# A change to a kernel

A Trainium2 kernel in Tile. Each change is traced through the code before it is run; then its result is given, and at the end why.

## The inputs

From the reference program:

~~~python
D_MODEL = 1024
BATCH = 1
SEQ = 256
DEPTH = 1
GRID_W = 64
CTX_LEN = 256
FNET_DIM = 512
FNET_GROUPS = 4
FNET_GROUP_DIM = FNET_DIM // FNET_GROUPS
HG_DIM = 512
HG_HEADS = 4
HG_HEAD_DIM = HG_DIM // HG_HEADS
HG_CHUNK = 16
D_FF = 2816
CONV_K = 3
N_MOD = 6
EPS = 1e-6
OFF_FNET = 0
OFF_Q = OFF_FNET + FNET_DIM
OFF_FF = OFF_Q + HG_DIM
OFF_FB = OFF_FF + HG_DIM
OFF_I = OFF_FB + HG_DIM
OFF_G = OFF_I + HG_DIM
OFF_GA = OFF_G + HG_DIM
OFF_GB = OFF_GA + D_MODEL
IN_DIM = OFF_GB + D_MODEL
N_MEM = 256
MIX_WIDTH = D_MODEL
POOL_WIDTH = MIX_WIDTH // 2
POOL_GROUPS = 4
POOL_GROUP_DIM = POOL_WIDTH // POOL_GROUPS
POOL_WINDOWS = (2, 4, 8, 16)
GLA_VALUE_WIDTH = MIX_WIDTH - POOL_WIDTH
GLA_KEY_WIDTH = GLA_VALUE_WIDTH // 2
GLA_HEADS = 4
GLA_DK = GLA_KEY_WIDTH // GLA_HEADS
GLA_DV = GLA_VALUE_WIDTH // GLA_HEADS
GLA_GATE_RANK = 16
GLA_GATE_NORMALIZER = 16.0
GLA_CHUNK = 64
OFF_Q_2 = POOL_WIDTH
OFF_K = OFF_Q_2 + GLA_KEY_WIDTH
OFF_V = OFF_K + GLA_KEY_WIDTH
def setup_inputs(seed=0):
    out = dict(first_inputs(seed))
    for name, value in second_inputs(seed + 1).items():
        if name != "x":
            out[name + "_2"] = value
    return out
def setup_inputs(seed=0):
    import zlib
    import numpy as np
    out = dict(_drawn_inputs(seed))
    spreads = {}
    factors = {'ctx': 3.802,
     'c_ctx': 3.253,
     'hg_lb': 8.0,
     'hg_onorm_g': 3.762,
     'ffn_conv_b': 7.614,
     'gk_b_2': 3.334,
     'gla_norm_w_2': 2.92,
     'norm_xattn_w_2': 8.0,
     'norm_mem_w_2': 6.968,
     'ffn_conv_b_2': 45.449,
     'norm_ffn_w_2': 8.0}
    for name, (base, spread) in spreads.items():
        noise = np.random.default_rng([zlib.crc32(name.encode()), seed]).standard_normal(out[name].shape)
        drawn = base * np.exp(spread * noise) if base else spread * noise
        out[name] = jnp.asarray(drawn.astype(out[name].dtype))
    for name, factor in factors.items():
        out[name] = (out[name] * factor).astype(out[name].dtype)
    return out
~~~

## The kernel

This version passes the check below. Parts that the changes do not touch are left out, as marked.

~~~python
# ... lines 1 to 3 stand in the diff
import numpy as np
import concourse.bass as bass
import concourse.tile as tile
from concourse import mybir
from concourse._compat import with_exitstack
F32 = mybir.dt.float32
F32R = mybir.dt.float32r
I8 = mybir.dt.uint8
AF = mybir.ActivationFunctionType
ALU = mybir.AluOpType
AX = mybir.AxisListType
P = 128
T = 256
D = 1024
KT = D // P
NH = 4
# ... lines 20 to 26 stand in the diff
VECS = {}
_n = 0
for _name, _w in (
    ("c", 8), ("cc", 8), ("hlb0", 4), ("hlb1", 4), ("n1g", 8), ("mng", 8), ("adab", 48),
    ("ong", 4), ("n2g", 8), ("fg", 8), ("cb1", 44), ("cw1", 44 * 9),
    ("nmg", 8), ("psc", 4), ("gkb", 2), ("gng", 1), ("nxg", 8), ("nfg", 8),
    ("cb2", 44), ("cw2", 44 * 3), ("nlg", 8),
):
    VECS[_name] = (_n, _w)
    _n += _w
NV = _n
NV0 = VECS["cb1"][0]
# ... lines 39 to 45 stand in the diff
            self.eng = eng
        def __getattr__(self, name):
            def call(*args, **kw):
                ins = getattr(self.eng, name)(*args, **kw)
                if ordered[0]:
# ... lines 51 to 57 stand in the diff
    wl_p = ctx.enter_context(tc.tile_pool(name="wlo", bufs=4))
    p8 = ctx.enter_context(tc.tile_pool(name="p8", bufs=9))
    p4 = ctx.enter_context(tc.tile_pool(name="p4", bufs=13))
    tmp = ctx.enter_context(tc.tile_pool(name="tmp", bufs=3))
    sm = ctx.enter_context(tc.tile_pool(name="sm", bufs=3))
    pa = ctx.enter_context(tc.tile_pool(name="pa", bufs=4, space=bass.MemoryType.PSUM))
    pb = ctx.enter_context(tc.tile_pool(name="pb", bufs=4, space=bass.MemoryType.PSUM))
    def bank(which="a"):
        if which == "a":
            return pa.tile([P, 512], F32, tag="a", name="psa")
        return pb.tile([P, 512], F32, tag="b", name="psb")
    def a8(name, shape=(P, KT, T), dt=F32):
        return p8.tile(list(shape), dt, tag="a8", name=name)
    def a4(name, shape=(P, NH, T), dt=F32):
        return p4.tile(list(shape), dt, tag="a4", name=name)
    def t2k(name, shape=(P, 512)):
        return tmp.tile(list(shape), F32, tag="t2", name=name, bufs=2)
    def t1k(name, shape=(P, T)):
        return tmp.tile(list(shape), F32, tag="t1", name=name, bufs=5)
    def halves(t, b, w):
        return t.rearrange("p (n two b) -> p n two b", two=2, b=b)[:, :, w, :]
    def cross(t, b, first=0):
        (_, parts), (d, _), (_, n) = t[:, first].ap[0], t.ap[1], t.ap[2]
        d = d if first == 0 else -d
        return bass.AP(t.tensor, t[:, first].offset, [list(t.ap[0]), [2 * b, n // (2 * b)], [d + b, 2], [1, b]])
    mem = a8("mem")
    vec = const.tile([P, NV], F32, name="vec")
    nc.scalar.dma_start(out=vec[:, 0:NV0], in_=a["vecs"][:, 0:NV0])
    def vc(name, i=0, n=None):
        o, w = VECS[name]
        n = w - i if n is None else n
        return vec[:, o + i:o + i + n]
    ident = const.tile([P, P], F32, name="ident")
# ... lines 91 to 97 stand in the diff
    masks = const.tile([P, 7, P], I8, name="masks")
# ... lines 99 to 120 stand in the diff
    nc.sync.dma_start(out=w[1], in_=a["wk"][0][:, 1024:])
    nc.sync.dma_start(out=sel, in_=a["sel"])
    nc.sync.dma_start(out=ident, in_=a["ident"])
    for i in (1, 2, 3):
        fetch("wk", i)
# ... lines 126 to 148 stand in the diff
        if next(turn) % 4 < deep:
            return a4("w" + kind, (P, 1024), F32R)
        pool = wh_p if kind == "h" else wl_p
        return pool.tile([P, 1024], F32R, tag="w" + kind, name="w" + kind)
    def take(name, chunk, k):
        n = where[name, chunk, k]
        split_to(n + AHEAD)
        return parts[n]
# ... lines 157 to 172 stand in the diff
                pass
    def weave(main, *sides):
        for n, _ in enumerate(main, 1):
            for side, every in sides:
                if n % every == 0:
                    next(side, None)
    def mm3(ps, lh, ll, rh, rl, start, stop, skip=False):
        te.matmul(ps, lhsT=lh, rhs=rh, start=start, stop=False, skip_group_check=skip)
        te.matmul(ps, lhsT=lh, rhs=rl, start=False, stop=False, skip_group_check=skip)
        te.matmul(ps, lhsT=ll, rhs=rh, start=False, stop=stop, skip_group_check=skip)
    def fm_tiles(name, chunks, kt, acts, evac, outer=False):
        per, i = 1024 // (kt * P), 0
        def part(ps, hi, lo, j, ah, al, k0, k1):
            for k in range(k0, k1):
                o = (j * kt + k) * P
                mm3(ps[:, :T], hi[:, o:o + P], lo[:, o:o + P], ah[:, k, :], al[:, k, :], k == 0, k == kt - 1)
        if outer:
            (ah, al), = acts
            n = 2 if per == 1 else 1
            todo = [(bank(), *take(name, c, p), j) for c in chunks[:n] for p in range(2) for j in range(per)]
            for k in range(kt):
                for ps, hi, lo, j in todo:
                    part(ps, hi, lo, j, ah, al, k, k + 1)
                yield
            for ps, hi, lo, j in todo:
                evac(i, ps[:, :T])
                i += 1
            chunks = chunks[n:]
        for c in chunks:
            for p in range(2):
                hi, lo = take(name, c, p)
                for j in range(per):
                    for n, (ah, al) in enumerate(acts):
                        ps = bank()
                        part(ps, hi, lo, j, ah, al, 0, kt)
                        evac(i, ps[:, :T]) if len(acts) == 1 else evac(i, n, ps[:, :T])
                        yield
                    i += 1
    def tm_tiles(name, chunks, acts, evac):
        banks = [bank() for _ in range(2 * len(acts))]
        k = 0
        for c in chunks:
            for p in range(2):
                hi, lo = take(name, c, p)
                for kk in range(2):
                    rh, rl = hi[:, kk * 512:(kk + 1) * 512], lo[:, kk * 512:(kk + 1) * 512]
                    for j, ps in enumerate(banks):
                        ah, al = acts[j // 2]
# ... lines 221 to 226 left out
                    yield
        for j, ps in enumerate(banks):
            evac(j, ps)
    def rstd_tm(accs, n, width):
        ps = bank("b")
        for j in range(n):
            for i, acc in enumerate(accs):
                te.matmul(ps[:, j:j + 1], lhsT=acc[:, j * P:(j + 1) * P], rhs=ones[:, 0:1],
                          start=i == 0, stop=i == len(accs) - 1)
        return rsqrt(ps, n, width)
    def rsqrt(ps, n, width):
        r = sm.tile([P, 8], F32, tag="rs", name="rs")
        v.tensor_scalar(out=r[:, :n], in0=ps[:, :n], scalar1=1.0 / width, scalar2=EPS, op0=ALU.mult, op1=ALU.add)
        q = sm.tile([P, 8], F32, tag="rq", name="rq")
        g.tensor_tensor(out=q[:, :n], in0=r[:, :n], in1=nhalf[:, :n], op=ALU.pow)
        return q
    def spread(q, cols, ps):
        for i, j in enumerate(cols):
            dg = sm.tile([P, P], F32, tag="dg", name="dg")
            v.tensor_scalar(out=dg, in0=ident, scalar1=q[:, j:j + 1], scalar2=None, op0=ALU.mult)
            te.matmul(ps[:, i * P:(i + 1) * P], lhsT=ones, rhs=dg, start=True, stop=True)
    class Sq:
        def __init__(self):
# ... lines 250 to 256 stand in the diff
            s.activation(out=q, in_=xt, func=AF.Square)
            if k == KT - 1:
                self.accs.append(q)
            else:
# ... lines 261 to 272 stand in the diff
    def hilo4(name):
        return a4(name + "h", dt=F32R), a4(name + "l", dt=F32R)
# ... lines 275 to 291 stand in the diff
                          start=i == 0, stop=i == n - 1, tile_position=(0, 32 * j))
            if i % 2 and i < n - 1:
                yield
        e = t2k("adae")
        s.copy(e, ps)
        yield
        pm = bank()
        m, nb = (8, 4) if n == 8 else (2, 2)
        for i in range(4):
            te.matmul(pm[:, m * i:m * i + m], lhsT=e[:, i * P:(i + 1) * P], rhs=sel[:, 0:8] if n == 8 else sel[:, 8:10],
                      start=True, stop=True)
        pv = pm[:, 0:4 * m].rearrange("p (i j w) -> p j i w", i=4, j=nb)
        c = slice(2 * first, 2 * first + 4 * nb)
        for w, dst in enumerate((mx, mc)[:2 if first == 0 else 1]):
# ... lines 306 to 315 stand in the diff
        spread(q, (0, 1), ps)
        r = sm.tile([P, T], F32, tag="rb", name=name, bufs=1)
        s.copy(r, ps[:, :T])
        return q, r
    lb = const.tile([P, 4], F32, name="lb")
    omlb = const.tile([P, 4], F32, name="omlb")
    mxl = const.tile([P, 4], F32, name="l0")
    v.tensor_tensor(out=mxl, in0=vc("hlb0"), in1=vc("hlb1"), op=ALU.max)
    e0 = const.tile([P, 8], F32, name="l1")
    v.tensor_tensor(out=e0[:, 0:4], in0=vc("hlb0"), in1=mxl, op=ALU.subtract)
    v.tensor_tensor(out=e0[:, 4:8], in0=vc("hlb1"), in1=mxl, op=ALU.subtract)
    e1 = const.tile([P, 8], F32, name="l2")
    s.activation(out=e1, in_=e0, func=AF.Exp)
    e2 = const.tile([P, 4], F32, name="l3")
    v.tensor_tensor(out=e2, in0=e1[:, 0:4], in1=e1[:, 4:8], op=ALU.add)
    e3 = const.tile([P, 4], F32, name="l4")
    v.reciprocal(e3, e2)
    v.tensor_tensor(out=lb, in0=e1[:, 0:4], in1=e3, op=ALU.mult)
    v.tensor_scalar(out=omlb, in0=lb, scalar1=-1.0, scalar2=1.0, op0=ALU.mult, op1=ALU.add)
    mems = hilo8("mem")
    split_to(0)
    for k in range(KT):
        gain_split_k(mem, vc("mng", k, 1), mems, k)
    kT = a8("kT")
    vM = a8("vM", (P, 2, D))
    qm, rm = [], []
    waiting = []
    def k_evac(i, ps):
        if i == 0:
            mem_sq = Sq()
            for k in range(KT):
                mem_sq.add(mem[:, k, :], k)
            waiting.append(mem_sq)
        if i == 2:
            q, r = rstd_both(waiting.pop(0), "rm")
            qm.append(q)
            rm.append(r)
        waiting.append((i, ps))
        while rm and waiting:
            i, ps = waiting.pop(0)
            v.tensor_tensor(out=kT[:, i, :], in0=ps, in1=rm[0], op=ALU.mult)
    def mem_values(half):
        return tm_tiles("wv", (2 * half, 2 * half + 1), [mems],
                        lambda j, ps: s.activation(out=vM[:, j, half * 512:(half + 1) * 512], in_=ps, func=AF.Copy,
                                                   scale=qm[0][:, j:j + 1]))
    hx, hc = [], []
    psx = bank("b")
    def stats(i, src):
        sq = Sq()
        for k in range(KT):
            sq.add(src[:, k, :], k)
        yield
        q = rstd_tm(sq.accs, 2, D)
# ... lines 369 to 392 stand in the diff
    keys, values, values2 = fm_tiles("wk", (0, 1, 2, 3), KT, [mems], k_evac), mem_values(0), mem_values(1)
    blocks, x_stats, c_stats = ada(0, 8, "b"), stats(0, x), stats(1, cx)
    step(keys, 3)
    nc.sync.dma_start(out=x, in_=a["xT"])
    fetch("wv", 1)
    fetch_ada(2)
    fetch("wv", 2)
    fetch_ada(3)
    step(keys, 2)
    v.memset(cs, 0.0)
    for i, nm in enumerate(("c", "cc")):
        sg = sm.tile([P, 8], F32, tag="csg", name="csg")
        s.activation(out=sg, in_=vc(nm), func=AF.Sigmoid)
        v.tensor_tensor(out=cs[:, :, i], in0=sg, in1=vc(nm), op=ALU.mult)
    step(keys)
    for gen, n in ((blocks, 1), (keys, 3), (values, 2), (blocks, 1), (values, 2),
                   (x_stats, 1), (values, 3), (x_stats, 1), (values, 2), (x_stats, 1), (blocks, 1)):
        step(gen, n)
    nc.sync.dma_start(out=cx, in_=a["ctxT"])
    fetch("wv", 3)
# ... lines 413 to 419 stand in the diff
    for gen, n in ((blocks, 1), (values2, 1), (c_stats, 1), (x_normed, 2)):
        step(gen, n)
    split_to(q_piece + 2)
    step(x_normed, 2)
    split_to(q_piece + 3)
    for gen, n in ((values2, 3), (x_normed, 4)):
        step(gen, n)
    tc.keep_in_program_order(nc.sync.dma_start(out=vec[:, NV0:], in_=a["vecs"][:, NV0:]))
    level = sm.tile([P, P], F32, tag="dg", name="level")
    tc.keep_in_program_order(nc.sync.dma_start(out=level, in_=a["level"]))
    for li, b in enumerate(LEVELS):
        g.tensor_scalar(out=masks[:, li, :], in0=level, scalar1=float(b), scalar2=None, op0=ALU.is_equal)
    ada_rest, ada_last = itertools.chain(ada(8, 8, "b"), ada(16, 4)), ada(20, 4)
    Q = a4("Q")
    def silu_evac(dst):
        def evac(i, ps):
            sg = t1k("sg")
            s.activation(out=sg, in_=ps, func=AF.Sigmoid)
            v.tensor_tensor(out=dst[:, i, :], in0=ps, in1=sg, op=ALU.mult)
        return evac
    queries = fm_tiles("wi", (2, 3), KT, [hx], silu_evac(Q), outer=True)
    step(queries, 8)
    step(c_normed, 8)
    run(queries)
    ordered[0] = False
    Fg, Kg = [a4("Fg", (P, 2, 2, T)) for _ in range(2)], [a4("Kg", (P, 2, 2, T)) for _ in range(2)]
    Cg, Lg = [a4("Cg", (P, 2, 2, T)) for _ in range(2)], [a4("Lg", (P, 2, 2, T)) for _ in range(2)]
    def gate_evac(d):
        def evac(h, n, ps):
            f, k = ((Fg, Kg), (Cg, Lg))[n]
            f, k = f[h // 2][:, d, h % 2, :], k[h // 2][:, d, h % 2, :]
            sg = t1k("sg")
            s.activation(out=sg, in_=ps, func=AF.Sigmoid)
            v.tensor_scalar(out=f, in0=sg, scalar1=omlb[:, h:h + 1], scalar2=lb[:, h:h + 1],
                            op0=ALU.mult, op1=ALU.add)
            v.tensor_scalar(out=k, in0=f, scalar1=-1.0, scalar2=1.0, op0=ALU.mult, op1=ALU.add)
        return evac
    weave(itertools.chain(fm_tiles("wi", (4, 5), KT, [hx, hc], gate_evac(0)),
                          fm_tiles("wi", (6, 7), KT, [hx, hc], gate_evac(1))),
          (ada_rest, 2))
    V = a8("V", (P, 4, 512))
    run(tm_tiles("wiv", (0, 1), [hx, hc], lambda j, ps: s.copy(V[:, j, :], ps)))
    rows = []
    def hgrn():
        S0 = a4("S0", (P, 2, NH, P))
        for d in range(2):
            E = a4("E")
            for h in range(NH):
# ... lines 468 to 478 stand in the diff
            Et = a4("Et", (P, 2, NH, P))
            for j in range(2):
                ps = bank("b")
                for h in range(NH):
                    te.transpose(ps[:, h * P:(h + 1) * P], E[:, h, j * P:(j + 1) * P], ident)
                s.copy(Et[:, j], ps.rearrange("p (h d) -> p h d", h=NH))
            ps = bank("b")
# ... lines 486 to 489 left out
            s.copy(S0[:, d], ps.rearrange("p (h d) -> p h d", h=NH))
            yield
        QG = [a4("QG", (P, 2, 2, T)) for _ in range(2)]
        KS = a4("KS")
        for hp in range(2):
            hs = slice(2 * hp, 2 * hp + 2)
            for d in range(2):
                v.tensor_tensor(out=QG[hp][:, 1 - d], in0=Q[:, hs], in1=Fg[hp][:, d], op=ALU.mult)
            v.tensor_tensor(out=KS[:, hs], in0=Kg[hp][:, 0], in1=Kg[hp][:, 1], op=ALU.add)
        Ad = a4("Ad", (P, NH, 2, P))
        At = a4("At", (P, NH, 2, P))
        for hp in range(2):
            ps = bank("b").rearrange("p (h j t) -> p h j t", h=2, j=2)
# ... lines 503 to 556 left out
        for h in range(NH):
            o = o_ps[h // 2][:, (h % 2) * T:(h % 2) * T + T]
            hs = slice(h * P, (h + 1) * P)
# ... lines 560 to 566 left out
    def readout(rows, ng, gate, hi, lo):
        sq = a4("rosq")
# ... lines 569 to 612 left out
    weave(itertools.chain(
# ... lines 614 to 617 left out
        fm_tiles("wi", (8, 9), KT, [hx], silu_evac(G)),
        fourier()), (recur, 2), (ada_rest, 5))
    run(ada_rest)
    run(recur)
# ... lines 622 to 624 left out
    readout(rows, lambda h: vc("ong", h, 1), G, lambda h: ybs[0][:, h, :], lambda h: ybs[1][:, h, :])
    mh, ml = hilo8("m")
    def gb_evac(i, ps):
        t = t1k("gbt")
        v.tensor_tensor(out=t, in0=ps, in1=GB[:, i, :], op=ALU.mult)
        v.tensor_tensor(out=t, in0=t, in1=GA[:, i, :], op=ALU.add)
        split(t, mh[:, i, :], ml[:, i, :])
    run(fm_tiles("wb", (0, 1), NH, [ybs], gb_evac))
    x1 = a8("x1")
    sq1 = Sq()
    def res_evac(dst, src, gain, after):
        def evac(i, ps):
            if gain is None:
                v.tensor_tensor(out=dst[:, i, :], in0=ps, in1=src[:, i, :], op=ALU.add)
            else:
                v.scalar_tensor_tensor(out=dst[:, i, :], in0=ps, scalar=gain(i), in1=src[:, i, :],
                                       op0=ALU.mult, op1=ALU.add)
# ... lines 642 to 681 stand in the diff
                o = i * P
                te.matmul(dn[i], lhsT=dh[:, o:o + P], rhs=gh, start=j == 0 and i % 2 == 0, stop=False,
                          skip_group_check=True)
# ... lines 685 to 703 stand in the diff
            return vc("cw1", f * 9 + i, 1)
# ... lines 705 to 735 stand in the diff
    gm2, pw = gp[:, 0], gp[:, 1]
    nc.sync.dma_start(out=gm2, in_=a["pool1"])
# ... lines 738 to 744 stand in the diff
    g.tensor_tensor(out=qr[:, 0:2], in0=q1[:, 0:2], in1=nhalf[:, 0:2], op=ALU.pow)
    v.tensor_tensor(out=q1[:, 2:4], in0=qr[:, 0:2], in1=qr[:, 0:2], op=ALU.mult)
    v.tensor_tensor(out=q1[:, 2:4], in0=ps[:, :, 1], in1=q1[:, 2:4], op=ALU.mult)
    v.tensor_scalar(out=q1[:, 2:4], in0=q1[:, 2:4], scalar1=1.0 / D, scalar2=EPS, op0=ALU.mult, op1=ALU.add)
# ... lines 749 to 779 stand in the diff
    yg = a4("yg", (P, 1024))[:, 0:512]
    for i in range(2):
        v.tensor_scalar(out=yg[:, i * T:(i + 1) * T], in0=ps[:, i * T:(i + 1) * T], scalar1=vc("gkb", i, 1), scalar2=None,
                        op0=ALU.add)
    tt = a4("yt", (P, 1024))
    t1, t2 = tt[:, 0:512], tt[:, 512:1024]
    s.activation(out=t1, in_=yg, func=AF.Abs)
    s.activation(out=t1, in_=t1, func=AF.Exp, scale=-1.0)
    s.activation(out=t1, in_=t1, func=AF.Ln, bias=1.0)
    v.scalar_tensor_tensor(out=t1, in0=yg, scalar=0.0, in1=t1, op0=ALU.min, op1=ALU.subtract)
    s.activation(out=t1, in_=t1, func=AF.Tanh, scale=1.0 / 32.0)
    v.tensor_scalar(out=t2, in0=t1, scalar1=-1.0, scalar2=1.0, op0=ALU.mult, op1=ALU.add)
    v.reciprocal(yg, t2)
    GT = a4("GT", (P, 4 * T))
    Gd = GT[:, 0:2 * T].rearrange("p (i t) -> p i t", i=2)
    v.scalar_tensor_tensor(out=Gd.rearrange("p i t -> p (i t)"), in0=t1, scalar=1.0, in1=yg, op0=ALU.add, op1=ALU.mult)
    V2, P2, R2 = a4("V2", (P, 2, 512)), a4("P2", (P, 2, 512)), a4("R2")
    rows = []
    def gla(Tg):
        QG = a4("QG", (P, 2, 2, T))
        KG = a4("KG", (P, 1024))[:, 0:512].rearrange("p (i t) -> p i t", i=2)
# ... lines 801 to 818 left out
        for li, b in enumerate(LEVELS):
# ... lines 820 to 827 left out
            dst = A2.rearrange("p i j r (n two b) -> p (i j r) n two b", two=2, b=b)[:, :, :, 1, :]
            src = ps.rearrange("p i j (r n b) -> p (i j r) n b", r=2, b=b)
# ... lines 830 to 845 left out
        ps = bank("b").rearrange("p (i r t) -> p i r t", i=2, r=2)
# ... lines 847 to 851 left out
        for h in range(NH):
            i, r = h // 2, h % 2
            o = o_ps[h // 2][:, (h % 2) * T:(h % 2) * T + T]
            hs = slice(h * P, (h + 1) * P)
# ... lines 856 to 882 left out
        tm_tiles("wv2", (0, 1), [(xh, xl)],
                 lambda j, ps: s.activation(out=V2[:, j, :], in_=ps, func=AF.Copy, scale=q2[:, j:j + 1])),
        tm_tiles("wp2", (0, 1), [(xh, xl)],
                 lambda j, ps: s.activation(out=P2[:, j, :], in_=ps, func=AF.Copy, scale=q2[:, j:j + 1])),
        fm_tiles("wr2", (0, 1), KT, [(xh, xl)], r2_evac),
# ... lines 888 to 890 left out
    x3 = a8("x3")
# ... lines 892 to 894 left out
    _, r3 = rstd_both(sq3, "r3")
    qT = a8("qT")
    ch, cl = hilo8("c")
    def attend(h):
        ps = bank("b").rearrange("p (j m) -> p j m", j=2)
# ... lines 900 to 905 left out
        nm = sm.tile([P, 2], F32, tag="snm", name="snm")
        v.tensor_scalar(out=nm, in0=m, scalar1=-0.0625, scalar2=None, op0=ALU.mult)
        e = t2k("pe", (P, 2, T))
        sums = sm.tile([P, 2], F32, tag="ssum", name="ssum")
        for j in range(2):
            s.activation(out=e[:, j, :], in_=ps[:, j, :], func=AF.Exp, scale=0.0625, bias=nm[:, j:j + 1],
                         accum_out=sums[:, j:j + 1])
        ri = sm.tile([P, 2], F32, tag="sri", name="sri")
        v.reciprocal(ri, sums)
        for j in range(2):
            v.tensor_scalar(out=e[:, j, :], in0=e[:, j, :], scalar1=ri[:, j:j + 1], scalar2=None, op0=ALU.mult)
        pt = bank("b").rearrange("p (k t) -> p k t", k=2)
# ... lines 918 to 922 left out
        for d in range(2):
            po = bank("b")
# ... lines 925 to 927 left out
            split(po[:, :T], ch[:, 2 * h + d, :], cl[:, 2 * h + d, :])
    def q_evac(i, ps):
        v.tensor_tensor(out=qT[:, i, :], in0=ps, in1=r3, op=ALU.mult)
        if i % 2 == 1:
# ... lines 932 to 959 stand in the diff
    s.copy(r5, ps5[:, :T])
    for k in (0, 6, 1, 2, 7, 3, 4, 5):
        if k < 6:
            v.tensor_tensor(out=y[:, k, :], in0=y[:, k, :], in1=ps5[:, :T], op=ALU.mult)
# ... lines 964 to 971 left out
def _fm(w):
    k, n = w.shape
    kt, nt = k // P, n // P
    per = CH // (kt * P)
    t = w.reshape(kt, P, nt // per, per, P).transpose(2, 1, 3, 0, 4)
    return _c(t.reshape(nt // per, P, CH))
# ... lines 978 to 981 left out
def _up(w):
    t = w.reshape(KT, P, 2, NF, P).transpose(3, 1, 2, 0, 4)
# ... lines 984 to 1022 left out
def layout(i):
    i = {k: np.asarray(v) for k, v in i.items()}
    w_in, w2 = i["w_in"][0], i["w_in_2"][0]
    cols = {
# ... lines 1027 to 1036 left out
    wg = np.zeros((D, P), np.float32)
# ... lines 1038 to 1069 left out
~~~

## The check

Each version is built for the chip and then run in the instruction-level simulator with its race detector on. The run must end, and the outputs must be finite and agree with the reference within bounds. A version can fail by a data race, a semaphore race, a deadlock, NaN or inf, wrong values, a read of memory that it has not written, or a refusal by the build. The simulator fills memory that was never written with NaN and refuses most reads of bytes that still belong to an earlier tile. Tile gives a tile its slot at its first write; tiles of one tag take their slots in the order in which the code first writes them, while other ready work may be reordered; a deadlock over slots is found when the kernel is built.

## Change 1, to the kernel above

~~~diff
--- before.py
+++ after.py
@@ -1,3 +1,4 @@
+import functools
 import itertools
 import math
 from contextlib import ExitStack
@@ -20,7 +21,7 @@
 FF = 2816
 NF = FF // P
 CH = 2048
-LAG = 2
+LAG = 3
 AHEAD = 2
 EPS = 1e-6
 LEVELS = (1, 2, 4, 8, 16, 32, 64)
@@ -39,7 +40,6 @@
 @with_exitstack
 def model(ctx: ExitStack, tc: tile.TileContext, a: dict, out: bass.AP):
     nc = tc.nc
-    g = nc.gpsimd
     ordered = [True]
     class Engine:
         def __init__(self, eng):
@@ -51,7 +51,7 @@
                     tc.keep_in_program_order(ins)
                 return ins
             return call
-    v, s, te = Engine(nc.vector), Engine(nc.scalar), Engine(nc.tensor)
+    v, s, te, g = Engine(nc.vector), Engine(nc.scalar), Engine(nc.tensor), Engine(nc.gpsimd)
     const = ctx.enter_context(tc.tile_pool(name="const", bufs=1))
     wr_p = ctx.enter_context(tc.tile_pool(name="wraw", bufs=6))
     wh_p = ctx.enter_context(tc.tile_pool(name="whi", bufs=4))
@@ -91,7 +91,7 @@
     sel = const.tile([P, 10], F32, name="sel")
     ones = const.tile([P, P], F32, name="ones")
     v.memset(ones, 1.0)
-    zero = const.tile([P, T], F32, name="zero")
+    zero = const.tile([P, 1], F32, name="zero")
     v.memset(zero, 0.0)
     nhalf = const.tile([P, 8], F32, name="nhalf")
     v.memset(nhalf, -0.5)
@@ -99,22 +99,20 @@
     x = a8("x")
     cx = a8("cx")
     fetched = {}
-    def raw_chunk(name, i, n=2, place=None):
-        if (name, i) in fetched:
-            return fetched.pop((name, i))
-        ws = []
-        for k in range(n):
-            w = place() if place else wr_p.tile([P, 1024], F32, tag="wr", name="wr")
-            nc.sync.dma_start(out=w, in_=a[name][i][:, k * 1024:(k + 1) * 1024])
-            ws.append(w)
-        return ws
-    def fetch(name, i):
-        fetched[name, i] = raw_chunk(name, i)
+    def raw(name, i, k, place=None):
+        if (name, i, k) in fetched:
+            return fetched.pop((name, i, k))
+        w = place() if place else wr_p.tile([P, 1024], F32, tag="wr", name="wr")
+        nc.sync.dma_start(out=w, in_=a[name][i][:, k * 1024:(k + 1) * 1024])
+        return w
+    def fetch(name, i, place=None):
+        for k in range(2):
+            fetched[name, i, k] = raw(name, i, k, place)
     def fetch_ada(nb):
         for r in range(2):
-            fetched["ada", nb * 2 + r] = raw_chunk("ada", nb * 2 + r, place=lambda: a4("ada", (P, 1024)))
+            fetch("ada", nb * 2 + r, lambda: a4("ada", (P, 1024)))
     w = [wr_p.tile([P, 1024], F32, tag="wr", name="wr") for _ in range(2)]
-    fetched["wk", 0] = w
+    fetched["wk", 0, 0], fetched["wk", 0, 1] = w
     nc.sync.dma_start(out=w[0], in_=a["wk"][0][:, 0:1024])
     for k in range(0, KT, 2):
         nc.sync.dma_start(out=mem[:, k:k + 2, :], in_=a["memT"][:, k:k + 2, :])
@@ -126,23 +124,23 @@
     fetch_ada(0)
     fetch("wv", 0)
     fetch_ada(1)
-    def fm_plan(name, chunks, n=2, deep=0):
-        return [(name, c, k, deep, v) for c in chunks for k in range(n)]
-    def ffn_plan(up, down, lo_up, lo_dn):
+    def fm_plan(name, chunks, n=2, deep=0, eng=v):
+        return [(name, c, k, deep, eng) for c in chunks for k in range(n)]
+    def ffn_plan(up, down, lo_up, lo_dn, first=()):
         p = []
         for j in range(NF + LAG):
             if j < NF:
-                p += [(up, j, k, 2, lo_up[k]) for k in range(2)]
-            if j >= LAG and (j - LAG) % 2 == 0:
-                p += [(down, (j - LAG) // 2, k, 2, lo_dn[k]) for k in range(2)]
+                p += [(up, j, k, 2, first[j][k] if j < len(first) else lo_up[k]) for k in range(2)]
+            if j >= LAG:
+                p.append((down, (j - LAG) // 2, (j - LAG) % 2, 2, lo_dn))
         return p
     plan = (
         fm_plan("wk", range(4)) + fm_plan("wv", range(4)) + fm_plan("wi", (2, 3), deep=4) + fm_plan("wi", (4, 5, 6, 7)) + fm_plan("wiv", (0, 1))
         + fm_plan("wi", (10, 11, 12, 13, 14, 15, 16, 17, 8, 9, 0, 1)) + fm_plan("wa", (0, 1)) + fm_plan("wb", (0, 1))
-        + fm_plan("wo", range(4)) + ffn_plan("up1", "dn1", (v, g), (g, g)) + fm_plan("wg", (0,), 1)
-        + fm_plan("wqk", (0, 1)) + fm_plan("wv2", (0, 1)) + fm_plan("wp2", (0, 1)) + fm_plan("wr2", (0, 1))
+        + fm_plan("wo", range(4)) + ffn_plan("up1", "dn1", (v, g), g, ((v, v), (g, g))) + fm_plan("wqk", (0, 1), deep=2, eng=g)
+        + fm_plan("wg", (0,), 1, eng=g) + fm_plan("wv2", (0, 1)) + fm_plan("wp2", (0, 1)) + fm_plan("wr2", (0, 1))
         + fm_plan("wo2", range(4)) + fm_plan("wq", range(4)) + fm_plan("wxo", range(4))
-        + ffn_plan("up2", "dn2", (v, v), (v, v)))
+        + ffn_plan("up2", "dn2", (v, v), v))
     where = {p[:3]: i for i, p in enumerate(plan)}
     parts, turn = [], itertools.count()
     def part_tile(kind, deep):
@@ -157,16 +155,11 @@
     def split_to(n):
         while len(parts) <= min(n, len(plan) - 1):
             nm, c, kk, deep, eng = plan[len(parts)]
-            w = raw_chunk(nm, c, 1 if nm == "wg" else 2) if kk == 0 else rest.pop()
-            if kk == 0 and len(w) == 2:
-                rest.append(w[1])
-            if kk == 0:
-                w = w[0]
+            w = raw(nm, c, kk)
             hi, lo = part_tile("h", deep), part_tile("l", deep)
             s.activation(out=hi, in_=w, func=AF.Copy)
             eng.tensor_tensor(out=lo, in0=w, in1=hi.bitcast(F32), op=ALU.subtract)
             parts.append((hi, lo))
-    rest = []
     def run(*gens):
         for gen in gens:
             for _ in gen:
@@ -250,7 +243,7 @@
             self.accs = []
         def add(self, xt, k):
             if not self.accs:
-                self.accs.append(sm.tile([P, T], F32, tag="sqa", name="sqa", bufs=2))
+                self.accs.append(sm.tile([P, T], F32, tag="sqa", name="sqa", bufs=1))
                 s.activation(out=self.accs[0], in_=xt, func=AF.Square)
                 return
             q = t1k("sq")
@@ -261,12 +254,15 @@
                 v.tensor_tensor(out=self.accs[0], in0=self.accs[0], in1=q, op=ALU.add)
     class SqSum:
         def __init__(self, cols, n):
-            self.ps, self.cols, self.n = bank(), cols, n
-        def add(self, xt, k):
-            q = t1k("sq")
-            s.activation(out=q, in_=xt, func=AF.Square)
+            self.cols, self.n, self.q = cols, n, {}
+        def square(self, xt, k):
+            self.q[k] = t1k("sq")
+            s.activation(out=self.q[k], in_=xt, func=AF.Square)
+        def add(self, k):
+            if k == 0:
+                self.ps = bank("b")
             for j in range(2):
-                te.matmul(self.ps[:, j * self.n:(j + 1) * self.n], lhsT=q[:, j * P:(j + 1) * P], rhs=self.cols(k),
+                te.matmul(self.ps[:, j * self.n:(j + 1) * self.n], lhsT=self.q[k][:, j * P:(j + 1) * P], rhs=self.cols(k),
                           start=k == 0 and j == 0, stop=k == KT - 1, skip_group_check=True)
     def hilo8(name):
         return a8(name + "h", dt=F32R), a8(name + "l", dt=F32R)
@@ -275,17 +271,13 @@
     def split(src, hi, lo):
         s.activation(out=hi, in_=src, func=AF.Copy)
         v.tensor_tensor(out=lo, in0=src, in1=hi.bitcast(F32), op=ALU.subtract)
-    def mod_split(t, shift, hs, k):
-        s.activation(out=hs[0][:, k, :], in_=t, func=AF.Identity, bias=shift)
-        v.scalar_tensor_tensor(out=hs[1][:, k, :], in0=t, scalar=shift, in1=hs[0][:, k, :].bitcast(F32),
-                               op0=ALU.add, op1=ALU.subtract)
     cs = const.tile([P, 8, 32], F32, name="cs")
     mx = const.tile([P, 48], F32, name="mx")
     mc = const.tile([P, 16], F32, name="mc")
     def ada(first, n, which="a"):
         ps = bank(which)
         for i in range(n):
-            w = raw_chunk("ada", first + i)
+            w = [raw("ada", first + i, k) for k in range(2)]
             for j in range(4):
                 k = i if n == 8 else i + 4 * (j // 2)
                 te.matmul(ps[32 * j:32 * j + 32, :], lhsT=cs[:, k, :], rhs=w[j // 2][:, j % 2 * 512:j % 2 * 512 + 512],
@@ -306,10 +298,14 @@
             v.tensor_tensor(out=dst[:, c].rearrange("p (j i) -> p j i", j=nb), in0=pv[:, :, :, w],
                             in1=vc("adab", 2 * first, 4 * nb).rearrange("p (j i) -> p j i", j=nb), op=ALU.add)
         yield
-    def gain_split_k(src, gain, hs, k):
+    def gain_hi(src, gain, hs, k):
         s.activation(out=hs[0][:, k, :], in_=src[:, k, :], func=AF.Copy, scale=gain)
+    def gain_lo(src, gain, hs, k):
         v.scalar_tensor_tensor(out=hs[1][:, k, :], in0=src[:, k, :], scalar=gain,
                                in1=hs[0][:, k, :].bitcast(F32), op0=ALU.mult, op1=ALU.subtract)
+    def gain_split_k(src, gain, hs, k):
+        gain_hi(src, gain, hs, k)
+        gain_lo(src, gain, hs, k)
     def rstd_both(sq, name):
         q = rstd_tm(sq.accs, 2, D)
         ps = bank("b")
@@ -369,24 +365,27 @@
         yield
         spread(q, (0, 1), psx[:, i * T:(i + 1) * T])
         yield
-    def normed(i, src, m, hs):
+    def normed(src, r, gain, shift, hs, splits={}):
+        t = {}
+        def scale(k):
+            t[k] = t1k("xn")
+            v.scalar_tensor_tensor(out=t[k], in0=src[:, k, :], scalar=gain[:, k:k + 1], in1=r[:, :T], op0=ALU.mult, op1=ALU.mult)
+        scale(0)
+        scale(1)
+        for k in range(KT):
+            s.activation(out=hs[0][:, k, :], in_=t[k], func=AF.Identity, bias=shift[:, k:k + 1])
+            if k + 2 < KT:
+                scale(k + 2)
+            v.scalar_tensor_tensor(out=hs[1][:, k, :], in0=t[k], scalar=shift[:, k:k + 1],
+                                   in1=hs[0][:, k, :].bitcast(F32), op0=ALU.add, op1=ALU.subtract)
+            if k in splits:
+                split_to(splits[k])
+            yield
+    def first_normed(i, src, m, hs):
         hs += hilo8("h")
         aa = const.tile([P, 8], F32, name="a1%d" % i)
         v.scalar_tensor_tensor(out=aa, in0=m[:, 8:16], scalar=1.0, in1=vc("n1g"), op0=ALU.add, op1=ALU.mult)
-        t = {}
-        def scale(k):
-            t[k] = t1k("xn")
-            v.scalar_tensor_tensor(out=t[k], in0=src[:, k, :], scalar=aa[:, k:k + 1], in1=psx[:, i * T:(i + 1) * T],
-                                   op0=ALU.mult, op1=ALU.mult)
-        scale(0)
-        scale(1)
-        for k in range(KT):
-            s.activation(out=hs[0][:, k, :], in_=t[k], func=AF.Identity, bias=m[:, k:k + 1])
-            if k + 2 < KT:
-                scale(k + 2)
-            v.scalar_tensor_tensor(out=hs[1][:, k, :], in0=t[k], scalar=m[:, k:k + 1],
-                                   in1=hs[0][:, k, :].bitcast(F32), op0=ALU.add, op1=ALU.subtract)
-            yield
+        yield from normed(src, psx[:, i * T:(i + 1) * T], aa, m, hs)
     def step(gen, n=1):
         for _ in range(n):
             next(gen, None)
@@ -413,7 +412,7 @@
     for gen, n in ((values2, 4), (c_stats, 1)):
         step(gen, n)
     q_piece = where["wi", 2, 0]
-    x_normed, c_normed = normed(0, x, mx, hx), normed(1, cx, mc, hc)
+    x_normed, c_normed = first_normed(0, x, mx, hx), first_normed(1, cx, mc, hc)
     for gen, n in ((blocks, 1), (values2, 1), (c_stats, 1)):
         step(gen, n)
     split_to(q_piece + 1)
@@ -468,11 +467,11 @@
                 fx = Cg[h // 2][:, d, h % 2, :]
                 if d == 0:
                     v.memset(E[:, h, T - 1:T], 1.0)
-                    v.tensor_tensor_scan(E[:, h, 0:T - 1][:, ::-1], fx[:, 1:T][:, ::-1], zero[:, 0:T - 1],
+                    v.tensor_tensor_scan(E[:, h, 0:T - 1][:, ::-1], fx[:, 1:T][:, ::-1], zero.to_broadcast([P, T - 1]),
                                          1.0, ALU.mult, ALU.add)
                 else:
                     v.memset(E[:, h, 0:1], 1.0)
-                    v.tensor_tensor_scan(E[:, h, 1:T], fx[:, 0:T - 1], zero[:, 0:T - 1], 1.0, ALU.mult, ALU.add)
+                    v.tensor_tensor_scan(E[:, h, 1:T], fx[:, 0:T - 1], zero.to_broadcast([P, T - 1]), 1.0, ALU.mult, ALU.add)
             for hp in range(2):
                 e = E[:, 2 * hp:2 * hp + 2, :]
                 v.tensor_tensor(out=e, in0=e, in1=Lg[hp][:, d], op=ALU.mult)
@@ -642,40 +641,53 @@
             for f in after:
                 f(dst[:, i, :], i)
         return evac
-    run(fm_tiles("wo", (0, 1, 2, 3), KT, [(mh, ml)], res_evac(x1, x, lambda i: mx[:, 16 + i:17 + i], [sq1.add]), outer=True))
-    run(ada_last)
+    outs = fm_tiles("wo", (0, 1, 2, 3), KT, [(mh, ml)], res_evac(x1, x, lambda i: mx[:, 16 + i:17 + i], [sq1.add]), outer=True)
+    step(outs, 10)
+    split_to(where["up1", 0, 1])
+    ordered[0] = True
     a2 = const.tile([P, 8], F32, name="a2")
     v.scalar_tensor_tensor(out=a2, in0=mx[:, 32:40], scalar=1.0, in1=vc("n2g"), op0=ALU.add, op1=ALU.mult)
+    run(outs)
+    step(ada_last)
     q1 = rstd_tm(sq1.accs, 2, D)
+    step(ada_last)
     ps1 = bank("b")
     spread(q1, (0, 1), ps1)
-    fh, fl = hilo8("f")
-    for k in range(KT):
-        t = t1k("nt")
-        v.scalar_tensor_tensor(out=t, in0=x1[:, k, :], scalar=a2[:, k:k + 1], in1=ps1[:, :T], op0=ALU.mult, op1=ALU.mult)
-        mod_split(t, mx[:, 24 + k:25 + k], (fh, fl), k)
-    def ffn(up, down, ah, al, conv, dst, src, gain, after, end=()):
+    fs = hilo8("f")
+    normed1 = normed(x1, ps1, a2, mx[:, 24:32], fs, {1: where["up1", 1, 0], 3: where["up1", 1, 1]})
+    step(normed1)
+    run(ada_last, normed1)
+    fh, fl = fs
+    def ffn(up, down, ah, al, conv, ready):
         dps = [bank("b") for _ in range(4)]
         dn = [dps[i // 2][:, (i % 2) * T:(i % 2) * T + T] for i in range(KT)]
-        def up_pairs(js):
-            todo = [(bank(), *take(up, j, w), w * NF + j) for j in js for w in range(2)]
-            todo = [todo] if js[0] == 0 else [todo[:1], todo[1:]]
-            z = []
-            for tiles in todo:
+        todo = []
+        def up_pair(j):
+            tiles = [(bank(), *take(up, j, w)) for w in range(2)]
+            for some in [tiles] if j == 0 else [tiles[:1], tiles[1:]]:
                 for k in range(KT):
-                    for ps, hi, lo, f in tiles:
+                    for ps, hi, lo in some:
                         mm3(ps[:, :T], hi[:, k * P:(k + 1) * P], lo[:, k * P:(k + 1) * P], ah[:, k, :], al[:, k, :],
                             k == 0, k == KT - 1)
-                z += [conv(ps[:, :T], f) for ps, hi, lo, f in tiles]
-            gs = []
-            for z0, z1 in zip(z[0::2], z[1::2]):
-                s.activation(out=z0, in_=z0, func=AF.Silu)
-                v.tensor_tensor(out=z0, in0=z0, in1=z1, op=ALU.mult)
-                gh = tmp.tile([P, T], F32R, tag="gh", name="gh")
-                gl = tmp.tile([P, T], F32R, tag="gl", name="gl")
-                split(z0, gh, gl)
-                gs.append((gh, gl))
-            return gs
+            (z0, taps0), (z1, taps1) = [conv(ps[:, :T], w * NF + j) for w, (ps, _, _) in enumerate(tiles)]
+            for n, (tap0, tap1) in enumerate(zip(taps0, taps1)):
+                if n == 1:
+                    low_parts()
+                tap0()
+                tap1()
+            n = where[up, 0, 0]
+            split_to(where[up, j + 2, 1] + (j + 2 >= LAG) if j + 2 < NF else len(parts) + 2)
+            gh = tmp.tile([P, T], F32R, tag="gh", name="gh", bufs=4)
+            gl = tmp.tile([P, T], F32R, tag="gl", name="gl", bufs=4)
+            s.activation(out=z0, in_=z0, func=AF.Silu)
+            v.tensor_tensor(out=z0, in0=z0, in1=z1, op=ALU.mult)
+            s.activation(out=gh, in_=z0, func=AF.Copy)
+            todo.append((gl, z0, gh))
+            return gh, gl
+        def low_parts():
+            while todo:
+                gl, z, gh = todo.pop()
+                v.tensor_tensor(out=gl, in0=z, in1=gh.bitcast(F32), op=ALU.subtract)
         def down_part(j, gh, gl):
             dh, dl = take(down, j // 2, j % 2)
             for i in range(KT):
@@ -685,19 +697,19 @@
                 te.matmul(dn[i], lhsT=dh[:, o:o + P], rhs=gl, start=False, stop=False, skip_group_check=True)
                 te.matmul(dn[i], lhsT=dl[:, o:o + P], rhs=gh, start=False, stop=j == NF - 1 and i % 2 == 1,
                           skip_group_check=True)
+                yield i
         gs = []
         for j in range(NF):
-            gs += up_pairs((j,))
+            gs.append(up_pair(j))
             if j >= LAG:
-                down_part(j - LAG, *gs[j - LAG])
-        for j in range(NF - LAG, NF):
-            down_part(j, *gs[j])
-        ev = res_evac(dst, src, gain, after)
-        for i in range(KT):
-            ev(i, dn[i])
-        for f in end:
-            for i in range(KT):
-                f(dst[:, i, :], i)
+                run(down_part(j - LAG, *gs[j - LAG]))
+        low_parts()
+        for j in range(NF - LAG, NF - 1):
+            run(down_part(j, *gs[j]))
+        for i in down_part(NF - 1, *gs[-1]):
+            if i % 2:
+                ready(i - 1, dn[i - 1])
+                ready(i, dn[i])
     def conv1(ps, f):
         acc = t1k("cv")
         def w(i):
@@ -705,31 +717,31 @@
         s.activation(out=acc, in_=ps, func=AF.Identity, scale=w(4), bias=vc("cb1", f, 1))
         z3 = ps.rearrange("p (r c) -> p r c", c=64)
         a3 = acc.rearrange("p (r c) -> p r c", c=64)
-        for dr in (-1, 0, 1):
-            for dc in (-1, 0, 1):
-                if dr == 0 and dc == 0:
-                    continue
-                ro, ri, nr = max(0, -dr), max(0, dr), 4 - abs(dr)
-                co, ci, ncl = max(0, -dc), max(0, dc), 64 - abs(dc)
-                o = a3[:, ro:ro + nr, co:co + ncl]
-                v.scalar_tensor_tensor(out=o, in0=z3[:, ri:ri + nr, ci:ci + ncl], scalar=w((dr + 1) * 3 + dc + 1),
-                                       in1=o, op0=ALU.mult, op1=ALU.add)
-        return acc
+        def tap(dr, dc):
+            ro, ri, nr = max(0, -dr), max(0, dr), 4 - abs(dr)
+            co, ci, ncl = max(0, -dc), max(0, dc), 64 - abs(dc)
+            o = a3[:, ro:ro + nr, co:co + ncl]
+            v.scalar_tensor_tensor(out=o, in0=z3[:, ri:ri + nr, ci:ci + ncl], scalar=w((dr + 1) * 3 + dc + 1),
+                                   in1=o, op0=ALU.mult, op1=ALU.add)
+        return acc, [functools.partial(tap, dr, dc) for dr in (-1, 0, 1) for dc in (-1, 0, 1) if dr or dc]
     xr = a8("xr")
     fg2 = const.tile([P, KT, 2], F32, name="fg2")
     v.memset(fg2, 1.0)
     v.tensor_tensor(out=fg2[:, :, 1], in0=vc("fg"), in1=vc("fg"), op=ALU.mult)
-    sums = []
-    def both_sums(xt, k):
-        if k == 0:
-            sums.append(SqSum(lambda k: fg2[:, k, :], 2))
-        sums[0].add(xt, k)
+    sums = SqSum(lambda k: fg2[:, k, :], 2)
     fm_ = const.tile([P, 8], F32, name="fm")
     v.tensor_tensor(out=fm_, in0=vc("fg"), in1=vc("nmg"), op=ALU.mult)
     xs = hilo8("xs")
     xh, xl = xs
-    ffn("up1", "dn1", fh, fl, conv1, xr, x1, lambda i: mx[:, 40 + i:41 + i],
-        [lambda _, i: gain_split_k(xr, fm_[:, i:i + 1], xs, i), both_sums])
+    def ready1(i, ps):
+        v.scalar_tensor_tensor(out=xr[:, i, :], in0=ps, scalar=mx[:, 40 + i:41 + i], in1=x1[:, i, :],
+                               op0=ALU.mult, op1=ALU.add)
+        gain_hi(xr, fm_[:, i:i + 1], xs, i)
+        sums.square(xr[:, i, :], i)
+        if i > 0:
+            gain_lo(xr, fm_[:, i - 1:i], xs, i - 1)
+    ffn("up1", "dn1", fh, fl, conv1, ready1)
+    gain_lo(xr, fm_[:, 7:8], xs, 7)
     gm1 = a4("poolm")
     nc.sync.dma_start(out=gm1, in_=a["pool0"])
     gp = a4("gp", (P, 2, NH, P))
@@ -738,7 +750,23 @@
     nc.sync.dma_start(out=pw, in_=a["pw"])
     gk = t1k("gk", (16, T))
     nc.sync.dma_start(out=gk, in_=a["gk"])
-    ps = sums[0].ps[:, 0:4].rearrange("p (j two) -> p j two", two=2)
+    QK = a4("QK")
+    Q2, K2 = QK[:, 0:2], QK[:, 2:4]
+    r2 = sm.tile([P, T], F32, tag="rb", name="r2", bufs=1)
+    def scaled(dst):
+        def evac(i, ps):
+            v.tensor_tensor(out=dst(i), in0=ps, in1=r2, op=ALU.mult)
+        return evac
+    def qk_evac(i, ps):
+        if i < 2:
+            v.scalar_tensor_tensor(out=Q2[:, i, :], in0=ps, scalar=0.125, in1=r2, op0=ALU.mult, op1=ALU.mult)
+        else:
+            v.tensor_tensor(out=K2[:, i - 2, :], in0=ps, in1=r2, op=ALU.mult)
+    qk = fm_tiles("wqk", (0, 1), KT, [xs], qk_evac, outer=True)
+    for k in range(KT):
+        step(qk)
+        sums.add(k)
+    ps = sums.ps[:, 0:4].rearrange("p (j two) -> p j two", two=2)
     q1 = sm.tile([P, 8], F32, tag="rs", name="q1")
     v.tensor_scalar(out=q1[:, 0:2], in0=ps[:, :, 0], scalar1=1.0 / D, scalar2=EPS, op0=ALU.mult, op1=ALU.add)
     qr = sm.tile([P, 8], F32, tag="rq", name="qr")
@@ -749,31 +777,22 @@
     q2 = sm.tile([P, 8], F32, tag="rq", name="q2")
     g.tensor_tensor(out=q2[:, 0:2], in0=q1[:, 2:4], in1=nhalf[:, 0:2], op=ALU.pow)
     v.tensor_tensor(out=q2[:, 0:2], in0=q2[:, 0:2], in1=qr[:, 0:2], op=ALU.mult)
+    hi, lo = take("wg", 0, 0)
+    psg = bank("b")
+    for k in range(KT):
+        mm3(psg[:, :T], hi[:, k * P:(k + 1) * P], lo[:, k * P:(k + 1) * P], xh[:, k, :], xl[:, k, :], k == 0, k == KT - 1)
     ps = bank("b")
     spread(q2, (0, 1), ps)
+    s.copy(r2, ps[:, :T])
+    glT = t1k("glT", (16, T))
+    v.tensor_tensor(out=glT, in0=psg[0:16, :T], in1=r2[0:16, :], op=ALU.mult)
+    run(qk)
+    ordered[0] = False
     spread(qr, (0, 1), ps[:, T:])
-    r2 = sm.tile([P, T], F32, tag="rb", name="r2", bufs=1)
-    s.copy(r2, ps[:, :T])
     x2 = a8("x2")
     for k in range(KT):
         v.scalar_tensor_tensor(out=x2[:, k, :], in0=xr[:, k, :], scalar=vc("fg", k, 1), in1=ps[:, T:],
                                op0=ALU.mult, op1=ALU.mult)
-    def scaled(dst):
-        def evac(i, ps):
-            v.tensor_tensor(out=dst(i), in0=ps, in1=r2, op=ALU.mult)
-        return evac
-    glT = t1k("glT", (16, T))
-    hi, lo = take("wg", 0, 0)
-    ps = bank("a")
-    for k in range(KT):
-        mm3(ps[:, :T], hi[:, k * P:(k + 1) * P], lo[:, k * P:(k + 1) * P], xh[:, k, :], xl[:, k, :], k == 0, k == KT - 1)
-    v.tensor_tensor(out=glT, in0=ps[0:16, :T], in1=r2[0:16, :], op=ALU.mult)
-    QK = a4("QK")
-    Q2, K2 = QK[:, 0:2], QK[:, 2:4]
-    def q2_evac(i, ps):
-        v.scalar_tensor_tensor(out=Q2[:, i, :], in0=ps, scalar=0.125, in1=r2, op0=ALU.mult, op1=ALU.mult)
-    run(fm_tiles("wqk", (0,), KT, [(xh, xl)], q2_evac),
-        fm_tiles("wqk", (1,), KT, [(xh, xl)], scaled(lambda i: K2[:, i, :])))
     ps = bank("b")
     for i in range(2):
         te.matmul(ps[:, i * T:(i + 1) * T], lhsT=gk[:, i * P:(i + 1) * P], rhs=glT, start=True, stop=True)
@@ -932,28 +951,33 @@
             attend(i // 2)
     run(fm_tiles("wq", (0, 1, 2, 3), KT, [ys], q_evac, outer=True))
     x4 = a8("x4")
-    fs = hilo8("fs")
+    us = hilo8("u")
     sq4 = Sq()
-    run(fm_tiles("wxo", (0, 1, 2, 3), KT, [(ch, cl)], res_evac(x4, x3, None, [lambda _, i: gain_split_k(x4, vc("nfg", i, 1), fs, i), sq4.add]), outer=True))
-    fh, fl = fs
+    run(fm_tiles("wxo", (0, 1, 2, 3), KT, [(ch, cl)], res_evac(x4, x3, None, [lambda _, i: gain_split_k(x4, vc("nfg", i, 1), us, i), sq4.add]), outer=True))
+    uh, ul = us
     _, r4 = rstd_both(sq4, "r4")
     def conv2(ps, f):
         z, acc = t1k("cz"), t1k("cv")
         v.tensor_tensor(out=z, in0=ps, in1=r4, op=ALU.mult)
         s.activation(out=acc, in_=z, func=AF.Identity, scale=vc("cw2", f * 3 + 2, 1), bias=vc("cb2", f, 1))
-        for i, d in ((1, 1), (0, 2)):
+        def tap(i):
+            d = 2 - i
             v.scalar_tensor_tensor(out=acc[:, d:], in0=z[:, 0:T - d], scalar=vc("cw2", f * 3 + i, 1), in1=acc[:, d:],
                                    op0=ALU.mult, op1=ALU.add)
-        return acc
-    x5 = a8("x5")
-    sums, y = [], a8("y")
-    def last_sum(xt, k):
-        if k == 0:
-            sums.append(SqSum(lambda k: ones[:, 0:1], 1))
-        sums[0].add(xt, k)
-    ffn("up2", "dn2", fh, fl, conv2, x5, x4, None, [last_sum],
-        [lambda xt, k: s.activation(out=y[:, k, :], in_=xt, func=AF.Copy, scale=vc("nlg", k, 1))])
-    q5 = rsqrt(sums[0].ps, 2, D)
+        return acc, [functools.partial(tap, i) for i in (1, 0)]
+    x5, y = a8("x5"), a8("y")
+    sums = SqSum(lambda k: ones[:, 0:1], 1)
+    def ready2(i, ps):
+        v.tensor_tensor(out=x5[:, i, :], in0=ps, in1=x4[:, i, :], op=ALU.add)
+        sums.square(x5[:, i, :], i)
+        if i > 2:
+            sums.add(i - 3)
+    ffn("up2", "dn2", uh, ul, conv2, ready2)
+    for k in range(KT - 3, KT):
+        sums.add(k)
+    for k in range(KT):
+        s.activation(out=y[:, k, :], in_=x5[:, k, :], func=AF.Copy, scale=vc("nlg", k, 1))
+    q5 = rsqrt(sums.ps, 2, D)
     ps5 = bank("b")
     spread(q5, (0, 1), ps5)
     r5 = t1k("r5")
~~~

### Trace

1. The diff in order.
   - Import of `functools`; `LAG` 2→3.
   - `g` becomes an `Engine` wrapper, so its order is kept too while `ordered[0]` is true.
   - `zero` shrinks to [P,1] and is broadcast in the scans.
   - `raw`/`fetch` are keyed per half chunk; `rest` goes.
   - `ffn_plan` places one down part per j; `wqk` moves before `wg`, deep 2, on `g`.
   - Tag `sqa` goes 2→1 buffer.
   - `SqSum` splits into `square` (tag `t1`) and `add` (bank "b").
   - `mod_split` goes; `normed` is made general.
   - `outs`/`ada_last` are stepped, and `ordered[0] = True` is set again.
   - `ffn` defers taps and low parts; `gh`/`gl` get 4 buffers; `ready` replaces the tail.
   - `conv1`/`conv2` return tap lists.
   - `ready1`, `qk` with `outer=True`, `sums.add` inside the qk loop, `wg` into `psg`, and `ordered[0] = False` after `run(qk)`.
   - The second FFN uses `ready2`, with `add` lagging by 3.

2. Fetch keys. `fetched["wk", 0, 0], fetched["wk", 0, 1] = w` matches `raw(nm, c, kk)`. `fetch_ada` stores ("ada", i, 0 and 1), and `ada` reads `[raw("ada", first + i, k) for k in range(2)]`. `wg` is planned with n=1, so only k=0 is read, 1024 columns. Closed.

3. Space. `gh` and `gl` go from 3 to 4 buffers of 1 KiB each, +2048 bytes. `sqa` gives back 1024 and `zero` 1020. The net is +4 bytes before padding, so growth is small.

4. `sqa` with one buffer. The mem `Sq` starts at `k_evac(0)` and is read by `rstd_both` at i=2. Steps 3 of `keys` precede the first `x_stats` step. `x_stats` reaches its `rstd_tm` on its second step, before `cx` is even fetched. `sq1` is read by `rstd_tm(sq1.accs...)` before later ones start. No overlap appears in the printed order.

5. Plan indices in FFN 1, relative to `where["up1",0,0]`=0. j=0: 0,1; j=1: 2,3; j=2: 4,5; for j≥3 the up parts are 3j-3 and 3j-2, and down (j-3) is 3j-1. So j=3: 6,7,8; j=21: 60,61,62; then down parts 19, 20, 21 are 63, 64, 65. `wqk` is 66 to 69, `wg` is 70, `wv2` starts at 71. `take(down, j // 2, j % 2)` finds its key at each j. The count agrees.

6. `gh`/`gl` lifetime. In `up_pair(j)` the tile for j is written while j-3, j-2 and j-1 are unread: four live, four buffers. `gl` for j is written by `low_parts()` inside the next `up_pair`, at n=1, and by the explicit `low_parts()` after the loop. `down_part(j)` runs after `up_pair(j+3)`, so it is written first. Closed.

7. `t1` in the convs (5 buffers). `conv2` holds cz, cv, cz, cv plus the previous z0 kept in `todo`: exactly 5. The pending z0 is released at n=1, and both conv2 tap lists have two entries. The count fits.

8. `ready2`: `square(i)`, then `add(i-3)` for i>2. At i=3 the tiles q0 to q3 are live, then q0 goes. At most 4 of 5 are held. Closed.

9. `ready1`: `sums.square(xr[:, i, :], i)` for i=0..7, with no `add` inside. `add(0)` is traced only after `step(qk)`. Eight `t1` tiles meet `bufs=5`. Question: can `square(5)` obtain a slot? Slots go to q0..q4, and q5 needs q0 released, which means after the `te.matmul` of `add(0)`. That matmul exists later in the trace, so it depends on whether anything before it on TensorE needs ScalarE work behind `square(5)`.

10. TensorE order before `add(0)`. `ordered[0]` is True from before `run(outs)` until after `run(qk)`, so both `s` and `te` instructions are kept in program order. Ahead of `add(0)` stand the last down part and the first trip of `qk`. With `outer=True`, kt=8, per = 1024 // 1024 = 1 and n = 2, so `todo` takes (0,0), (0,1), (1,0), (1,1), which are parts 66, 67, 68 and 69. The k=0 trip issues `mm3` on all four before its `yield`.

11. Which of those parts are split before `ready1`? The loop is `while len(parts) <= min(n, ...)`. At j=19: `split_to(where[up, 21, 1] + 1)` = 62, length 63. At j=20: the takes of 57, 58 reach only 60; `split_to(len(parts) + 2)` = 65, length 66. At j=21: takes of 60, 61 reach 63; `split_to(68)`, length 69, last index 68. `down_part(18)` takes 62 and reaches 64; parts 63, 64 and 65 reach 65, 66 and 67. So the length is still 69 when the `ready` calls run, and part 69 is unsplit.

12. Part 69 is made in the first `step(qk)`: `take` of 67 calls `split_to(69)`, which issues `s.activation(out=hi, in_=w, func=AF.Copy)`. That lies on ScalarE after `square(7)`, since `ffn(...)` has fully run by then and `qk` is a generator.
    The chain:
    - `square(5)` on ScalarE waits for q0's slot.
    - q0's slot waits for `add(0)` on TensorE.
    - `add(0)` stands behind the k=0 `mm3` on part 69.
    - That `mm3` waits for the hi activation of part 69.
    - The activation stands behind `square(5)` in kept ScalarE order.

    This is a cycle.

13. Ways out tested. Could another `t1` slot be free? The tag has 5 buffers; with every conv tile released, q0..q4 still occupy all five. Could TensorE run `add(0)` first? `te` is wrapped and ordered. The Trainium skill's TensorE page lets the queue pull only LDWEIGHTS ahead, while MATMULs stay in program order. Could the split be pulled ahead on ScalarE? Its order is kept by `tc.keep_in_program_order(ins)`, and the skill's PSUM page calls the ScalarE queue strict FIFO. Nothing opens the cycle.

14. Other places. `add(0)` takes bank "b" while `dps` holds all four; VectorE frees `dps[0]` through `ready1(0)` and `ready1(1)`, which do not wait on the squares, so this closes. `psg` in bank "b" is read by `v` only. `glT` reads `r2` after `s.copy(r2, ps[:, :T])`. `g.tensor_tensor` on the splits reads SBUF only. `zero.to_broadcast` is a step-0 read of one written column.

15. Forecast: the certain fault is the slot cycle of steps 9 to 12, independent of timing because both engine orders are kept. Slots are resolved when the kernel is built, so it should surface there, before any value is computed. The remaining doubt is how strictly the kept order binds ScalarE. If it did not, part 69 could be split early and the cycle would open.

Verdict before the run: it deadlocks (chance of passing: 9 in 100).

### Result

The version deadlocked.

~~~text
DeadlockException: Deadlock detected!
Tile wr_6564 (needed by I-6565, InstDMACopy from kernel.py::106) is waiting for a slot of tag 'wr' (without tag= or offset=, a tile's tag is its name) of pool 'wraw' (bufs=6); all of that tag's slots are held by wr_6271, wr_6278, wr_6285, wr_6414, wr_6497, wr_6536.
Tile sq_6240 (needed by I-6241, InstActivation from kernel.py::49) is waiting for a slot of tag 't1' of pool 'tmp' (bufs=5); all of that tag's slots are held by sq_6204, sq_6208, sq_6219, sq_6224, sq_6235.
If the tiles on a line above must be live at the same time, raise bufs= for their tag or give some of them another tag.
  line 1089, in kernel: with tile.TileContext(nc) as tc:
~~~

## Trying a fix

Step 12 holds: `sq_6240` is `square(5)`, and the five `t1` holders are q0 to q4. The `wr` line is backlog, its splits standing behind that wait. Only part 69 misses the early splits, so splitting it at the start of `ready1` suffices and keeps the deferred sums.

~~~diff
--- before.py
+++ after.py
@@ -735,4 +735,6 @@
     xh, xl = xs
     def ready1(i, ps):
+        if i == 0:
+            split_to(where["wqk", 1, 1])
         v.scalar_tensor_tensor(out=xr[:, i, :], in0=ps, scalar=mx[:, 40 + i:41 + i], in1=x1[:, i, :],
                                op0=ALU.mult, op1=ALU.add)
~~~

Part 69 is then split ahead of `square(0)`. The k=0 trip of `qk` needs only early work, so `add(0)`, `add(1)` and `add(2)` free slots for squares 5, 6 and 7. Part 69 is odd and takes `whi` and `wlo` slots; with 65 and 67 live, four buffers suffice. Parts 70 and 71 stay later, needed by no sum. The risk is another cycle further on, or a value fault, that this deadlock hid. Chance of passing: 83 in 100.

The patched version passed the check.

The run confirms that splitting part 69 ahead of the squares opens the cycle, and that no second fault stood behind it in this check; the patched version was not run on a chip. The patch cures the fault. It gives up only the later place of one split, which now stands before the first `gain_hi` on ScalarE. `ready2` needs no mending, since its sums follow three squares behind.

## Why change 1 failed

The case turns on tile slots under kept order. A write waits until the readers of the tile whose slot it takes have finished, and while `ordered[0]` is True no later instruction of the same engine may overtake it. The rule comes from the code, `bufs=5` and `keep_in_program_order`.

Before the change, `SqSum.add` issued each square together with its two matmuls, and `ordered[0]` was still False there.

On a chip. The build stops while the instructions are being ordered, so no program exists and nothing reaches a chip.

The trace in hindsight. Steps 9, 11 and 12 decided it, and all three hold. The doubt in step 15, "how strictly the kept order binds ScalarE", is settled for this build: the order held and the build stopped. The trace did not foresee the `wr` line, which follows from the same blockage. The cycle rested on printed lines only.

To carry over. When a change separates the producer of a rotating tile from the last reader that releases it, on engines kept in program order, count the tiles of that tag that are live in between. If they exceed `bufs`, check that nothing the releasing reader needs, or an instruction kept ahead of it needs, weight splits from `split_to` included, stands behind the producer that will block.
